# A change to a kernel

A Trainium2 kernel in Tile for eight cores. Each change is traced through the code before it is run; then its result is given, and at the end why.

## The inputs

From the reference program:

~~~python
D_MODEL = 1024
BATCH = 1
SEQ = 256
DEPTH = 1
HGRN_HEADS = 8
HGRN_DK = D_MODEL // HGRN_HEADS
HGRN_DV = D_MODEL // HGRN_HEADS
HGRN_CHUNK = 64
MOBA_HEADS = 8
MOBA_HD = D_MODEL // MOBA_HEADS
MOBA_BLOCK = 256
MOBA_TOPK = 3
MOBA_QCHUNK = 16
ROPE_THETA = 10000.0
D_FF = ((8 * D_MODEL + 3 * 256 - 1) // (3 * 256)) * 256
N_PROJ = 2 * HGRN_HEADS * HGRN_DK + 2 * HGRN_HEADS * HGRN_DV + 3 * MOBA_HEADS * MOBA_HD + 2 * D_MODEL
DN_ALPHA = (2.0 * DEPTH) ** 0.25
DN_BETA = (8.0 * DEPTH) ** -0.25
LN_EPS = 1e-5
RMS_EPS = 1e-6
kernel_name = 'hybrid_hgrn2_moba_deepnorm'
_drawn_inputs = setup_float32
def setup_float32(seed: int = 0) -> dict:
    key = jax.random.key(0)
    ks = jax.random.split(key, 16)
    def nrm(k, shape, scale):
        return jax.random.normal(k, shape, jnp.float32) * scale
    d_a = HGRN_HEADS * HGRN_DV
    d_b = MOBA_HEADS * MOBA_HD
    return {
        'x': nrm(ks[0], (BATCH, SEQ, D_MODEL), 1.0),
        'w_in': nrm(ks[1], (DEPTH, D_MODEL, N_PROJ), D_MODEL ** -0.5),
        'lb_logits': nrm(ks[2], (DEPTH + 1, HGRN_HEADS * HGRN_DK), 0.1),
        'hgrn_norm_w': 1.0 + nrm(ks[3], (DEPTH, d_a), 0.02),
        'w_branch_a': nrm(ks[4], (DEPTH, d_a, D_MODEL), d_a ** -0.5),
        'w_branch_b': nrm(ks[5], (DEPTH, d_b, D_MODEL), d_b ** -0.5),
        'b_gate': nrm(ks[6], (DEPTH, 2 * D_MODEL), 0.1),
        'w_out': nrm(ks[7], (DEPTH, D_MODEL, D_MODEL), D_MODEL ** -0.5 * DN_BETA),
        'ln1_w': 1.0 + nrm(ks[8], (DEPTH, D_MODEL), 0.02),
        'ln1_b': nrm(ks[9], (DEPTH, D_MODEL), 0.02),
        'w_ffn_in': nrm(ks[10], (DEPTH, D_MODEL, 2 * D_FF), D_MODEL ** -0.5),
        'w_ffn_down': nrm(ks[11], (DEPTH, D_FF, D_MODEL), D_FF ** -0.5 * DN_BETA),
        'ln2_w': 1.0 + nrm(ks[12], (DEPTH, D_MODEL), 0.02),
        'ln2_b': nrm(ks[13], (DEPTH, D_MODEL), 0.02),
    }
def setup_float32(seed=0):
    import zlib
    import numpy as np
    out = dict(_drawn_inputs(seed))
    spreads = {}
    factors = {'lb_logits': 8.0,
     'hgrn_norm_w': 24.97,
     'b_gate': 7.994,
     'ln1_w': 2.88,
     'ln1_b': 2.726,
     'ln2_w': 24.012,
     'ln2_b': 22.881,
     'w_branch_b': 3.19}
    for name, (base, spread) in spreads.items():
        noise = np.random.default_rng([zlib.crc32(name.encode()), seed]).standard_normal(out[name].shape)
        drawn = base * np.exp(spread * noise) if base else spread * noise
        out[name] = jnp.asarray(drawn.astype(out[name].dtype))
    for name, factor in factors.items():
        out[name] = (out[name] * factor).astype(out[name].dtype)
    return out
def setup_inputs():
    return {k: jnp.asarray(v).astype(jnp.bfloat16) for k, v in setup_float32(0).items()}
~~~

## The kernel

This version passes the check below. Lines that stand in the diff are not repeated here, as marked.

~~~python
import numpy as np
import ml_dtypes
import concourse.bass as bass
import concourse.tile as tile
from concourse import mybir
BF = mybir.dt.bfloat16
F32 = mybir.dt.float32
A = mybir.AluOpType
AF = mybir.ActivationFunctionType
AX8 = ("core_a", "core_b", "hbm")
GROUP = [list(range(8))]
D = 1024
S = 256
NK = 8
FF = 2816
FC = FF // 8
ALPHA = 2.0 ** 0.25
LN_EPS = 1e-5
RMS_EPS = 1e-6
SCALE = 128 ** -0.5
LB_MIN = 5e-5
def input_shard_spec():
    return {
        "lb_logits": (None, AX8),
        "hgrn_norm_w": (None, AX8),
        "w_branch_a": (None, None, AX8),
        "w_branch_b": (None, None, AX8),
        "w_out": (None, None, AX8),
        "w_ffn_down": (None, AX8, None),
    }
def _rope_tables():
    half = 64
# ... lines 33 to 42 stand in the diff
    out = outs[0]
    rope_d = nc.inline_tensor(_rope_tables(), name="rope_tab")
    bo_d = nc.inline_tensor(_block_ones(), name="blk_ones")
    with tc.sbuf_pool(name="sb", bufs=1) as sb, tc.psum_pool(name="ps", bufs=8) as pp:
        def tl(shape, dt, name):
            return sb.tile(shape, dt, name=name)
# ... lines 49 to 59 stand in the diff
        wt = {}
        def load_group(g):
# ... lines 62 to 109 stand in the diff
                        pattern=[[-1, 128]], channel_multiplier=1)
        mneg = tl([128, 128], BF, "mneg")
        P.memset(mneg[:], 0.0)
        P.affine_select(out=mneg[:], in_=mneg[:], compare_op=A.is_ge, fill=-30000.0, base=0,
                        pattern=[[-1, 128]], channel_multiplier=1)
        m01 = tl([128, 128], BF, "m01")
# ... lines 116 to 126 stand in the diff
        gA = [tl([128, NK, 128], BF, f"gA{h}") for h in H]
        rA = [tl([128, NK, 128], BF, f"rA{h}") for h in H]
        stA = [tl([128, NK, 2], F32, f"stA{h}") for h in H]
        rO = [tl([128, 128], BF, f"rO{h}") for h in H]
        pA = [tl([128, NK, 128], BF, f"pA{h}") for h in H]
        oA = [tl([128, D], BF, f"oA{h}") for h in H]
        shared = [t[:] for l in (yaA, ybA, gA, rA, stA, rO, pA, oA) for t in l]
        with tc.collective(replica_groups=GROUP, shared_outs=shared, sems=16) as cc:
            sems = list(cc.sems)
            def bcast(i, dst, src, **kw):
                inc = cc.remote_dma_broadcast_einops(dst, src, remote_sem=sems[i], **kw)
                cc.wait_inc(sems[i], inc, acquire=[dst])
            xT = tl([128, NK, S], BF, "xT")
            for a in range(2):
                for q in range(2):
                    pt = ps(f"xt{a}{q}", BF)
                    for i in range(4):
                        k = 4 * q + i
                        T.transpose(pt[:, 128 * i:128 * (i + 1)], xn[:, a, 128 * k:128 * (k + 1)], ident[:])
                    dst = xT[:, 4 * q:4 * q + 4, 128 * a:128 * (a + 1)]
                    src = pt[:, 0:512].rearrange("p (k t) -> p k t", k=4)
                    if q == 0:
# ... lines 149 to 176 stand in the diff
            V.tensor_scalar(lt[:, LD], lt[:, LD], 40.0, -40.0, A.min, A.max)
            SC.activation(lt[:, LE], lt[:, LD], AF.Exp)
            SC.activation(lt[:, LP], lt[:, LE], AF.Ln, bias=1.0)
# ... lines 180 to 209 stand in the diff
            M8 = Mc[:].rearrange("p (m u) -> p m u", u=8)
            c4 = lambda o: ca[:, o:o + 8].rearrange("p (m u) -> p m u", u=2)
            c8 = lambda o: ca[:, o:o + 8].rearrange("p (m u) -> p m u", u=4)
            P.tensor_tensor(ca[:, 0:8], M2[:, :, 1], M2[:, :, 0], A.subtract)
            P.tensor_tensor(c4(8), M4[:, :, 1:2].broadcast_to([128, 4, 2]), M4[:, :, 0:2], A.subtract)
            P.tensor_tensor(c4(16), M4[:, :, 2:4], M4[:, :, 1:2].broadcast_to([128, 4, 2]), A.subtract)
            P.tensor_tensor(c8(24), M8[:, :, 3:4].broadcast_to([128, 2, 4]), M8[:, :, 0:4], A.subtract)
            P.tensor_tensor(c8(32), M8[:, :, 4:8], M8[:, :, 3:4].broadcast_to([128, 2, 4]), A.subtract)
            P.tensor_tensor(ca[:, 40:48], Mc[:, 7:8].broadcast_to([128, 8]), Mc[:, 0:8], A.subtract)
# ... lines 219 to 293 stand in the diff
                pt = ps(f"pt{h}", BF)
                for j in range(h + 1):
                    T.transpose(pt[:, 128 * j:128 * (j + 1)], pn[:, 128 * j:128 * (j + 1)], ident[:])
                pT = tl([128, n], BF, f"pT{h}")
                V.tensor_copy(pT[:], pt[:, 0:n])
                y_ps = ps(f"yb{h}")
                for j in range(h + 1):
                    T.matmul(y_ps[:, 0:128], mv[:, j, :], pT[:, 128 * j:128 * (j + 1)],
                             start=(j == 0), stop=(j == h))
                yT = tl([128, 128], BF, f"ybT{h}")
# ... lines 304 to 382 stand in the diff
                for j, (w, y) in enumerate(((wb["w_branch_b"], ybA[h]), (wb["w_branch_a"], yaA[h]))):
                    z = ps(f"z{j}{h}")
# ... lines 385 to 473 stand in the diff
                T.transpose(at[0:96, 256:384], act[:, 256:352], ident[:])
                aT = tl([128, 3, 128], BF, f"actT{h}")
                V.tensor_copy(aT[:, 0:2, :], at[:, 0:256].rearrange("p (f t) -> p f t", f=2))
                SC.activation(aT[0:96, 2, :], at[0:96, 256:384], AF.Copy)
                part = tl([128, D], BF, f"part{h}")
                for n in range(2):
                    dp = ps(f"dp{n}{h}")
                    for f in range(3):
                        kk = 128 if f < 2 else 96
                        T.matmul(dp[:, 0:512], aT[0:kk, f, :], wfd[0:kk, f, 512 * n:512 * (n + 1)],
                                 start=(f == 0), stop=(f == 2))
                    if n == 0:
                        V.tensor_copy(part[:, 0:512], dp[:, 0:512])
                    else:
                        SC.activation(part[:, 512:1024], dp[:, 0:512], AF.Copy)
                bcast(12 + h, pA[h][:], part[:], rearrange="R (S p) (j c) -> S (p j) R c", sizes=dict(j=8))
            def own_x1(h):
                st = tl([128, 2], F32, f"ost{h}")
                cp = tl([128, 128], BF, f"ocp{h}")
                V.tensor_scalar(cp[:], rO[h][:], 1.0, 0.0, A.mult, A.add, accum_out=st[:, 0:1])
                SC.activation(cp[:], rO[h][:], AF.Square, accum_out=st[:, 1:2])
                bp = ps(f"bp{h}")
# ... lines 496 to 508 stand in the diff
                for r in range(NK):
                    T.matmul(yp[:, 0:128], ident[:], pA[h][:, r, :], start=(r == 0), stop=(r == NK - 1))
                z = tl([128, 128], F32, f"z2{h}")
                st = tl([128, 2], F32, f"fst{h}")
                V.scalar_tensor_tensor(z[:], yp[:, 0:128], 1.0, x1s[h][:], A.mult, A.add, accum_out=st[:, 0:1])
                sq = tl([128, 128], BF, f"fsq{h}")
                SC.activation(sq[:], z[:], AF.Square, accum_out=st[:, 1:2])
                bp = ps(f"bp2{h}")
# ... lines 517 to 533 stand in the diff
~~~

## The check

Each version is built for the chip and then run in the instruction-level simulator with its race detector on. The run must end, and the outputs must be finite and agree with the reference within bounds. A version can fail by a data race, a semaphore race, a deadlock, NaN or inf, wrong values, a read of memory that it has not written, or a refusal by the build. The simulator fills memory that was never written with NaN and refuses most reads of bytes that still belong to an earlier tile. Tile gives a tile its slot at its first write; tiles of one tag take their slots in the order in which the code first writes them, while other ready work may be reordered; a deadlock over slots is found when the kernel is built.

## Change 1, to the kernel above

~~~diff
--- before.py
+++ after.py
@@ -33,10 +33,11 @@
     inv = 10000.0 ** (-np.arange(half, dtype=np.float64) / half)
     ang = np.arange(S, dtype=np.float64)[None, :] * inv[:, None]
     c, s = np.cos(ang), np.sin(ang)
-    return np.concatenate([np.concatenate([c, c], 0), np.concatenate([-s, s], 0)], 1).astype(ml_dtypes.bfloat16)
+    t = np.concatenate([np.concatenate([c, c], 0), np.concatenate([s, -s], 0)], 1) * 128 ** -0.25
+    return t.astype(ml_dtypes.bfloat16)
 def _block_ones():
     i = np.arange(128) // 8
-    return (i[:, None] == i[None, :]).astype(np.float32)
+    return (i[:, None] == i[None, :]).astype(np.float32) / 1024
 def kernel(tc: tile.TileContext, ins: dict, outs: list) -> None:
     nc = tc.nc
     V, SC, P, T, SY = nc.vector, nc.scalar, nc.gpsimd, nc.tensor, nc.sync
@@ -49,11 +50,19 @@
         def ps(name, dt=F32):
             n = 512 if dt == F32 else 1024
             return pp.tile([128, n], dt, name=name, tag="ps")
-        SC.preload_act_table_set("natural_log_exp_and_others")
         xn = tl([128, 2, D], BF, "xn")
         xsrc = ins["x"][0].rearrange("(a p) d -> p a d", p=128)
+        vrow = tl([32, 128], BF, "vrow")
+        wz = tl([128, 512], BF, "wz")
+        V.memset(wz[:], 0.0)
+        P.memset(vrow[:], 0.0)
         for a in range(2):
-            SY.dma_start(out=xn[:, a, :], in_=xsrc[:, a, :])
+            SC.dma_start(out=xn[:, a, :], in_=xsrc[:, a, :])
+        SC.preload_act_table_set("natural_log_exp_and_others")
+        SC.dma_start(out=vrow[19:21, :], in_=ins["lb_logits"][:, :])
+        SC.dma_start(out=vrow[0:8, :], in_=ins["ln1_w"][0].rearrange("(r c) -> r c", c=128))
+        SC.dma_start(out=vrow[8:16, :], in_=ins["ln1_b"][0].rearrange("(r c) -> r c", c=128))
+        SC.dma_start(out=vrow[16:17, :], in_=ins["hgrn_norm_w"][:, :])
         pid = SY.partition_id()
         wr = ins["w_in"][0].rearrange("(k p) n -> p k n", p=128)
         G_HQ, G_HF, G_HI, G_HG, G_MQ, G_MK, G_MV, G_GA, G_GB = range(9)
@@ -62,48 +71,45 @@
             t = tl([128, NK, 128], BF, f"w{g}")
             SY.dma_start(out=t[:], in_=wr[:, :, bass.ds(pid * 128 + g * 1024, 128)])
             wt[g] = t
-        for g in (G_HF, G_HQ):
-            load_group(g)
-        vrow = tl([32, 128], BF, "vrow")
-        P.memset(vrow[:], 0.0)
-        SC.dma_start(out=vrow[19:21, :], in_=ins["lb_logits"][:, :])
-        SC.dma_start(out=vrow[0:8, :], in_=ins["ln1_w"][0].rearrange("(r c) -> r c", c=128))
-        SC.dma_start(out=vrow[8:16, :], in_=ins["ln1_b"][0].rearrange("(r c) -> r c", c=128))
-        SC.dma_start(out=vrow[16:17, :], in_=ins["hgrn_norm_w"][:, :])
+        load_group(G_HF)
+        load_group(G_HQ)
         SY.dma_start(out=vrow[17:19, :],
                      in_=ins["b_gate"][0].rearrange("(g n) -> g n", g=2)[:, bass.ds(pid * 128, 128)])
+        SY.dma_start(out=vrow[21:22, :], in_=ins["ln1_w"][:, bass.ds(pid * 128, 128)])
         rope = tl([128, 2, S], BF, "rope")
-        SC.dma_start(out=rope[:], in_=rope_d[:, :].rearrange("p (c t) -> p c t", c=2))
         load_group(G_MK)
+        SY.dma_start(out=rope[:], in_=rope_d[:, :].rearrange("p (c t) -> p c t", c=2))
         load_group(G_MQ)
         load_group(G_HI)
+        load_group(G_HG)
         load_group(G_MV)
-        load_group(G_HG)
-        bo = tl([128, 128], F32, "bo")
-        SC.dma_start(out=bo[:], in_=bo_d[:, :])
         load_group(G_GA)
         load_group(G_GB)
         wb = {}
-        for nm in ("w_branch_a", "w_branch_b", "w_out"):
+        def load_w(nm):
             t = tl([128, NK, 128], BF, nm + "_t")
             SY.dma_start(out=t[:], in_=ins[nm][0].rearrange("(p k) n -> p k n", k=NK))
             wb[nm] = t
+        load_w("w_branch_b")
+        load_w("w_branch_a")
         xown = tl([128, 2, 128], BF, "xown")
         SY.dma_start(out=xown[:], in_=xsrc[:, :, bass.ds(pid * 128, 128)])
+        load_w("w_out")
         wfi = tl([128, NK, 2, FC], BF, "wfi")
         wfsrc = ins["w_ffn_in"][0].rearrange("(k p) n -> p k n", p=128)
-        for j in range(2):
-            for kk in range(2):
+        for kk in range(2):
+            for j in range(2):
                 SY.dma_start(out=wfi[:, 4 * kk:4 * kk + 4, j, :],
                              in_=wfsrc[:, 4 * kk:4 * kk + 4, bass.ds(pid * FC + j * FF, FC)])
         wfd = tl([128, 3, D], BF, "wfd")
         SY.dma_start(out=wfd[:, 0:2, :], in_=ins["w_ffn_down"][0, 0:256].rearrange("(k p) n -> p k n", p=128))
         SY.dma_start(out=wfd[0:96, 2, :], in_=ins["w_ffn_down"][0, 256:352])
+        bo = tl([128, 128], F32, "bo")
+        SY.dma_start(out=bo[:], in_=bo_d[:, :])
         lnv = tl([128, 4, 128], BF, "lnv")
         for i, nm in enumerate(("ln1_w", "ln1_b", "ln2_w", "ln2_b")):
             v = ins[nm][0].rearrange("(j c) -> j c", c=128)
-            for p in range(1):
-                SC.dma_start(out=lnv[:, i, :], in_=v.unsqueeze(0).broadcast_to([16, 8, 128]))
+            SY.dma_start(out=lnv[:, i, :], in_=v.unsqueeze(0).broadcast_to([16, 8, 128]))
         ident = tl([128, 128], BF, "ident")
         P.memset(ident[:], 1.0)
         P.affine_select(out=ident[:], in_=ident[:], compare_op=A.is_equal, fill=0.0, base=0,
@@ -116,11 +122,9 @@
         P.memset(m01[:], 1.0)
         P.affine_select(out=m01[:], in_=m01[:], compare_op=A.is_ge, fill=0.0, base=0,
                         pattern=[[1, 128]], channel_multiplier=-1)
-        zrow = tl([1, 128], BF, "zrow")
-        P.memset(zrow[:], 0.0)
-        eps = tl([128, 2], F32, "eps")
-        P.memset(eps[:, 0:1], RMS_EPS)
-        P.memset(eps[:, 1:2], LN_EPS)
+        zrow = wz[0:1, 0:128]
+        zcol = tl([128, 1], F32, "zcol")
+        P.memset(zcol[:], 0.0)
         H = range(2)
         yaA = [tl([128, NK, 128], BF, f"yaA{h}") for h in H]
         ybA = [tl([128, NK, 128], BF, f"ybA{h}") for h in H]
@@ -149,28 +153,15 @@
                         V.tensor_copy(dst, src)
                     else:
                         SC.activation(dst, src, AF.Copy)
-            def projT(g, name):
-                p = ps(name)
-                for k in range(NK):
-                    T.matmul(p[:, 0:S], wt[g][:, k, :], xT[:, k, :], start=(k == 0), stop=(k == NK - 1))
-                return p
-            def projN(g, name):
-                r = []
-                for h in H:
-                    p = ps(f"{name}{h}")
-                    for k in range(NK):
-                        T.matmul(p[:, 0:128], xT[:, k, 128 * h:128 * (h + 1)], wt[g][:, k, :],
-                                 start=(k == 0), stop=(k == NK - 1))
-                    r.append(p)
-                return r
-            p_hf = projT(G_HF, "p_hf")
-            p_hq = projT(G_HQ, "p_hq")
             pv = ps("pv", BF)
             T.transpose(pv[:, 0:32], vrow[:], ident[0:32, 0:32])
             vcol = tl([128, 32], F32, "vcol")
             V.tensor_copy(vcol[:], pv[:, 0:32])
             vcb = tl([128, 32], BF, "vcb")
-            V.tensor_copy(vcb[:], pv[:, 0:32])
+            P.tensor_copy(vcb[:], vcol[:])
+            vh = tl([128, 8], F32, "vh")
+            P.tensor_scalar(vh[:, 0:6], vcol[:, 16:22], 0.5, None, A.mult)
+            NWH, BGH, W1H = vh[:, 0:1], (vh[:, 1:2], vh[:, 2:3]), vh[:, 5:6]
             lt = tl([128, 8], F32, "lt")
             LD, LE, LP, LB, LBF, L1M = [slice(i, i + 1) for i in range(6)]
             V.tensor_tensor(lt[:, LD], vcol[:, 20:21], vcol[:, 19:20], A.subtract)
@@ -180,30 +171,56 @@
             SC.activation(lt[:, LB], lt[:, LP], AF.Exp, scale=-1.0)
             V.tensor_scalar(lt[:, LBF], lt[:, LB], LB_MIN, None, A.max)
             V.tensor_tensor(lt[:, L1M], lt[:, LD], lt[:, LP], A.subtract)
+            def projT(g, name):
+                p = ps(name)
+                for k in range(NK):
+                    T.matmul(p[:, 0:S], wt[g][:, k, :], xT[:, k, :], start=(k == 0), stop=(k == NK - 1))
+                return p
+            def projN(g, name):
+                p = ps(name)
+                for h in H:
+                    for k in range(NK):
+                        T.matmul(p[:, 128 * h:128 * (h + 1)], xT[:, k, 128 * h:128 * (h + 1)], wt[g][:, k, :],
+                                 start=(k == 0), stop=(k == NK - 1))
+                return p
+            p_hf = projT(G_HF, "p_hf")
             zc = tl([128, S], F32, "zc")
             V.tensor_scalar(zc[:], p_hf[:, 0:S], -40.0, None, A.max)
             Ez = tl([128, S], F32, "Ez")
             SC.activation(Ez[:], zc[:], AF.Exp, scale=-1.0)
+            l2 = tl([128, S], F32, "l2")
+            SC.activation(l2[:], Ez[:], AF.Ln, scale=lt[:, LBF], bias=1.0)
             l1 = tl([128, S], F32, "l1")
             SC.activation(l1[:], Ez[:], AF.Ln, bias=1.0)
-            l2 = tl([128, S], F32, "l2")
-            SC.activation(l2[:], Ez[:], AF.Ln, scale=lt[:, LBF], bias=1.0)
             G = tl([128, S], F32, "G")
             V.tensor_tensor_scan(G[:], l2[:], l1[:], 0.0, A.add, A.subtract)
             w1 = tl([128, S], F32, "w1")
             P.tensor_tensor(w1[:], zc[:], l1[:], A.add)
+            Gv = G[:].rearrange("p (b s) -> p b s", s=16)
+            aC = tl([128, S], F32, "aC")
+            aCv = aC[:].rearrange("p (b s) -> p b s", s=16)
+            V.tensor_tensor(aCv, Gv, Gv[:, :, 7:8].broadcast_to([128, 16, 16]), A.subtract)
+            Mc = tl([128, 16], F32, "Mc")
+            P.tensor_copy(Mc[:], Gv[:, :, 7])
+            kg = tl([128, S], F32, "kg")
+            V.tensor_tensor(kg[:], w1[:], aC[:], A.add)
+            KC = tl([128, S], BF, "KC")
+            SC.activation(KC[:], kg[:], AF.Exp, scale=-1.0, bias=lt[:, L1M])
+            p_hq = projT(G_HQ, "p_hq")
             qc = tl([128, S], F32, "qc")
             V.tensor_scalar(qc[:], p_hq[:, 0:S], -40.0, None, A.max)
             Eq = tl([128, S], F32, "Eq")
             SC.activation(Eq[:], qc[:], AF.Exp, scale=-1.0)
             lq = tl([128, S], F32, "lq")
             SC.activation(lq[:], Eq[:], AF.Ln, bias=1.0)
-            Gv = G[:].rearrange("p (b s) -> p b s", s=16)
-            aC = tl([128, S], F32, "aC")
-            aCv = aC[:].rearrange("p (b s) -> p b s", s=16)
-            V.tensor_tensor(aCv, Gv, Gv[:, :, 7:8].broadcast_to([128, 16, 16]), A.subtract)
-            Mc = tl([128, 16], F32, "Mc")
-            P.tensor_copy(Mc[:], Gv[:, :, 7])
+            sg = tl([128, S], F32, "sg")
+            SC.activation(sg[:], lq[:], AF.Exp, scale=-1.0)
+            Qs = tl([128, S], F32, "Qs")
+            P.tensor_tensor(Qs[:], qc[:], sg[:], A.mult)
+            eq = tl([128, S], F32, "eq")
+            SC.activation(eq[:], aC[:], AF.Exp)
+            QC = tl([128, S], BF, "QC")
+            V.tensor_tensor(QC[:], Qs[:], eq[:], A.mult)
             ca = tl([128, 56], F32, "ca")
             M2 = Mc[:].rearrange("p (m u) -> p m u", u=2)
             M4 = Mc[:].rearrange("p (m u) -> p m u", u=4)
@@ -219,75 +236,102 @@
             P.tensor_tensor(ca[:, 48:56], Mc[:, 8:16], Mc[:, 7:8].broadcast_to([128, 8]), A.subtract)
             cf = tl([128, 56], F32, "cf")
             SC.activation(cf[:], ca[:], AF.Exp)
-            kg = tl([128, S], F32, "kg")
-            V.tensor_tensor(kg[:], w1[:], aC[:], A.add)
-            KC = tl([128, S], BF, "KC")
-            SC.activation(KC[:], kg[:], AF.Exp, scale=-1.0, bias=lt[:, L1M])
-            aq = tl([128, S], F32, "aq")
-            P.tensor_tensor(aq[:], aC[:], lq[:], A.subtract)
-            eq = tl([128, S], F32, "eq")
-            SC.activation(eq[:], aq[:], AF.Exp)
-            QC = tl([128, S], BF, "QC")
-            V.tensor_tensor(QC[:], qc[:], eq[:], A.mult)
             KB = tl([128, 8, 2, 16], BF, "KB")
             KC2 = KC[:].rearrange("p (m u s) -> p m u s", u=2, s=16)
             V.tensor_tensor(KB[:, :, 0, :], KC2[:, :, 0, :],
                             cf[:, 0:8].unsqueeze(2).broadcast_to([128, 8, 16]), A.mult)
-            P.tensor_copy(KB[:, :, 1, :], KC2[:, :, 1, :])
-            def lvl(src, b, first, off, name):
+            V.tensor_copy(KB[:, :, 1, :], KC2[:, :, 1, :])
+            def lvl(src, b, first, off, name, eng=V):
                 n = 128 // b
                 u = b // 16
                 t = tl([128, n, u, 16], BF, name)
                 sv = src[:].rearrange("p (m w u s) -> p m w u s", w=2, u=u, s=16)
-                for m in range(n):
-                    V.tensor_tensor(t[:, m], sv[:, m, 0 if first else 1],
-                                    cf[:, off + m * u:off + (m + 1) * u].unsqueeze(2).broadcast_to([128, u, 16]),
-                                    A.mult)
+                eng.tensor_tensor(t[:], sv[:, :, 0 if first else 1],
+                                  cf[:, off:off + n * u].rearrange("p (m u) -> p m u", u=u)
+                                  .unsqueeze(3).broadcast_to([128, n, u, 16]), A.mult)
                 return t[:].rearrange("p m u s -> p (m u s)")
             K32 = lvl(KC, 32, True, 8, "K32")
             Q32 = lvl(QC, 32, False, 16, "Q32")
             K64 = lvl(KC, 64, True, 24, "K64")
             Q64 = lvl(QC, 64, False, 32, "Q64")
-            K128 = lvl(KC, 128, True, 40, "K128")
-            Q128 = lvl(QC, 128, False, 48, "Q128")
+            K128 = lvl(KC, 128, True, 40, "K128", P)
+            Q128 = lvl(QC, 128, False, 48, "Q128", P)
             KBf = KB[:].rearrange("p m u s -> p m (u s)")
+            SC.preload_act_table_set("exp_and_others")
             def rope_proj(g, name):
                 p = projT(g, "p_" + name)
-                pb = tl([128, S], BF, name + "_b")
-                SC.activation(pb[:], p[:, 0:S], AF.Copy)
                 sw = tl([128, S], BF, name + "_s")
-                pr = ps("pr_" + name)
-                T.matmul(pr[:, 0:S], rotm[:], pb[:], start=True, stop=True)
-                t1 = tl([128, S], BF, name + "_1")
-                V.tensor_tensor(t1[:], pr[:, 0:S], rope[:, 1, :], A.mult)
+                SC.activation(sw[64:128, :], p[0:64, 0:S], AF.Copy)
+                SC.activation(sw[0:64, :], p[64:128, 0:S], AF.Copy)
                 t0 = tl([128, S], BF, name + "_0")
                 V.tensor_tensor(t0[:], p[:, 0:S], rope[:, 0, :], A.mult)
+                t1 = tl([128, S], BF, name + "_1")
+                V.tensor_tensor(t1[:], sw[:], rope[:, 1, :], A.mult)
                 r = tl([128, S], BF, name + "_r")
                 V.tensor_tensor(r[:], t0[:], t1[:], A.add)
                 return r
-            rotm = tl([128, 128], BF, "rotm")
-            P.tensor_copy(rotm[:, 0:64], ident[:, 64:128])
-            P.tensor_copy(rotm[:, 64:128], ident[:, 0:64])
             kr = rope_proj(G_MK, "mk")
             qr = rope_proj(G_MQ, "mq")
             p_hi = projN(G_HI, "p_hi")
             hv = tl([128, 2, 128], BF, "hv")
-            for h in H:
-                SC.activation(hv[:, h, :], p_hi[h][:, 0:128], AF.Copy)
+            V.tensor_copy(hv[:].rearrange("p a b -> p (a b)"), p_hi[:, 0:S])
+            p_hg = projN(G_HG, "p_hg")
+            th = tl([128, S], BF, "hgt")
+            SC.activation(th[:], p_hg[:, 0:S], AF.Tanh, scale=0.5)
+            hgs = tl([128, S], F32, "hgs")
+            V.scalar_tensor_tensor(hgs[:], th[:], 1.0, p_hg[:, 0:S], A.add, A.mult)
+            def hgrn(h):
+                a_ps = ps(f"a{h}")
+                T.matmul(a_ps[:, 0:128], zrow, zrow, start=True, stop=False)
+                for b in range(4):
+                    m = 4 * h + b
+                    t0 = 128 * h + 32 * b
+                    T.matmul(a_ps[32 * b:32 * b + 16, 32 * b:32 * b + 16], KC[:, t0:t0 + 16], QC[:, t0:t0 + 16],
+                             start=False, stop=False)
+                    T.matmul(a_ps[32 * b:32 * b + 32, 32 * b + 16:32 * b + 32], KBf[:, m, :],
+                             QC[:, t0 + 16:t0 + 32], start=False, stop=False)
+                for b in range(2):
+                    o = 32 * (2 * h + b)
+                    T.matmul(a_ps[64 * b:64 * b + 32, 64 * b + 32:64 * b + 64], K32[:, o:o + 32], Q32[:, o:o + 32],
+                             start=False, stop=False)
+                T.matmul(a_ps[0:64, 64:128], K64[:, 64 * h:64 * h + 64], Q64[:, 64 * h:64 * h + 64],
+                         start=False, stop=False)
+                T.matmul(a_ps[:, 0:128], zrow, zrow, start=False, stop=True)
+                aT = tl([128, 128], BF, f"aT{h}")
+                V.tensor_tensor(aT[:], a_ps[:, 0:128], m01[:], A.mult)
+                o_ps = ps(f"o{h}")
+                if h:
+                    a2 = ps("a2")
+                    T.matmul(a2[:, 0:128], K128, Q128, start=True, stop=True)
+                    aT2 = tl([128, 128], BF, "aT2")
+                    SC.activation(aT2[:], a2[:, 0:128], AF.Copy)
+                    T.matmul(o_ps[:, 0:128], aT2[:], hv[:, 0, :], start=True, stop=False)
+                T.matmul(o_ps[:, 0:128], aT[:], hv[:, h, :], start=(h == 0), stop=True)
+                st = tl([128, 4], F32, f"rst{h}")
+                sq = tl([128, 128], BF, f"rsq{h}")
+                SC.activation(sq[:], o_ps[:, 0:128], AF.Square, scale=128 ** -0.5, accum_out=st[:, 0:1])
+                P.tensor_scalar(st[:, 1:2], st[:, 0:1], RMS_EPS, -0.5, A.add, A.pow)
+                y = tl([128, 128], BF, f"ya{h}")
+                V.scalar_tensor_tensor(y[:], o_ps[:, 0:128], st[:, 1:2], hgs[:, 128 * h:128 * (h + 1)],
+                                       A.mult, A.mult)
+                yt = ps(f"yt{h}", BF)
+                T.transpose(yt[:, 0:128], y[:], ident[:])
+                yT = tl([128, 128], BF, f"yaT{h}")
+                V.tensor_scalar(yT[:], yt[:, 0:128], NWH, None, A.mult)
+                bcast(2 * h + 1, yaA[h][:], yT[:], repeat="R (a k) t -> S (R a) k t", sizes=dict(k=8))
+            hgrn(0)
             p_mv = projN(G_MV, "p_mv")
             mv = tl([128, 2, 128], BF, "mv")
-            for h in H:
-                V.tensor_copy(mv[:, h, :], p_mv[h][:, 0:128])
+            SC.activation(mv[:].rearrange("p a b -> p (a b)"), p_mv[:, 0:S], AF.Copy)
             def attention(h):
                 n = 128 * (h + 1)
                 s_ps = ps(f"s{h}")
                 T.matmul(s_ps[:, 0:n], qr[:, 128 * h:128 * (h + 1)], kr[:, 0:n], start=True, stop=False)
                 T.matmul(s_ps[:, n - 128:n], ident[:], mneg[:], start=False, stop=True)
                 sm = tl([128, 4], F32, f"sm{h}")
-                V.reduce_max(sm[:, 0:1], s_ps[:, 0:n], axis=mybir.AxisListType.X)
-                V.tensor_scalar(sm[:, 1:2], sm[:, 0:1], -SCALE, None, A.mult)
+                V.reduce_max(sm[:, 0:1], s_ps[:, 0:n], axis=mybir.AxisListType.X, negate=True)
                 pr = tl([128, n], BF, f"pr{h}")
-                SC.activation(pr[:], s_ps[:, 0:n], AF.Exp, scale=SCALE, bias=sm[:, 1:2], accum_out=sm[:, 2:3])
+                SC.activation(pr[:], s_ps[:, 0:n], AF.Exp, bias=sm[:, 0:1], accum_out=sm[:, 2:3])
                 V.reciprocal(sm[:, 3:4], sm[:, 2:3])
                 pn = tl([128, n], BF, f"pn{h}")
                 V.tensor_scalar(pn[:], pr[:], sm[:, 3:4], None, A.mult)
@@ -304,79 +348,21 @@
                 SC.activation(yT[:], y_ps[:, 0:128], AF.Copy)
                 bcast(2 * h, ybA[h][:], yT[:], repeat="R (a k) t -> S (R a) k t", sizes=dict(k=8))
             attention(0)
-            p_hg = projN(G_HG, "p_hg")
-            hgs = []
-            for h in H:
-                c = tl([128, 128], F32, f"hgc{h}")
-                V.tensor_scalar(c[:], p_hg[h][:, 0:128], -40.0, None, A.max)
-                e = tl([128, 128], F32, f"hge{h}")
-                SC.activation(e[:], c[:], AF.Exp, scale=-1.0)
-                l = tl([128, 128], F32, f"hgl{h}")
-                SC.activation(l[:], e[:], AF.Ln, bias=1.0)
-                g = tl([128, 128], F32, f"hgg{h}")
-                SC.activation(g[:], l[:], AF.Exp, scale=-1.0)
-                o = tl([128, 128], F32, f"hgs{h}")
-                P.tensor_tensor(o[:], c[:], g[:], A.mult)
-                hgs.append(o)
-            def hgrn(h):
-                a_ps = ps(f"a{h}")
-                T.matmul(a_ps[:, 0:128], zrow[:], zrow[:], start=True, stop=False)
-                for b in range(4):
-                    m = 4 * h + b
-                    t0 = 128 * h + 32 * b
-                    T.matmul(a_ps[32 * b:32 * b + 16, 32 * b:32 * b + 16], KC[:, t0:t0 + 16], QC[:, t0:t0 + 16],
-                             start=False, stop=False)
-                    T.matmul(a_ps[32 * b:32 * b + 32, 32 * b + 16:32 * b + 32], KBf[:, m, :],
-                             QC[:, t0 + 16:t0 + 32], start=False, stop=False)
-                for b in range(2):
-                    o = 32 * (2 * h + b)
-                    T.matmul(a_ps[64 * b:64 * b + 32, 64 * b + 32:64 * b + 64], K32[:, o:o + 32], Q32[:, o:o + 32],
-                             start=False, stop=False)
-                T.matmul(a_ps[0:64, 64:128], K64[:, 64 * h:64 * h + 64], Q64[:, 64 * h:64 * h + 64],
-                         start=False, stop=False)
-                T.matmul(a_ps[:, 0:128], zrow[:], zrow[:], start=False, stop=True)
-                aT = tl([128, 128], BF, f"aT{h}")
-                V.tensor_tensor(aT[:], a_ps[:, 0:128], m01[:], A.mult)
-                o_ps = ps(f"o{h}")
-                if h:
-                    a2 = ps("a2")
-                    T.matmul(a2[:, 0:128], K128, Q128, start=True, stop=True)
-                    aT2 = tl([128, 128], BF, "aT2")
-                    SC.activation(aT2[:], a2[:, 0:128], AF.Copy)
-                    T.matmul(o_ps[:, 0:128], aT2[:], hv[:, 0, :], start=True, stop=False)
-                T.matmul(o_ps[:, 0:128], aT[:], hv[:, h, :], start=(h == 0), stop=True)
-                st = tl([128, 4], F32, f"rst{h}")
-                sq = tl([128, 128], BF, f"rsq{h}")
-                SC.activation(sq[:], o_ps[:, 0:128], AF.Square, accum_out=st[:, 0:1])
-                SC.activation(st[:, 1:2], st[:, 0:1], AF.Ln, scale=1.0 / 128, bias=eps[:, 0:1])
-                SC.activation(st[:, 2:3], st[:, 1:2], AF.Exp, scale=-0.5)
-                y = tl([128, 128], BF, f"ya{h}")
-                V.scalar_tensor_tensor(y[:], o_ps[:, 0:128], st[:, 2:3], hgs[h][:], A.mult, A.mult)
-                yt = ps(f"yt{h}", BF)
-                T.transpose(yt[:, 0:128], y[:], ident[:])
-                yT = tl([128, 128], BF, f"yaT{h}")
-                V.tensor_scalar(yT[:], yt[:, 0:128], vcol[:, 16:17], None, A.mult)
-                bcast(2 * h + 1, yaA[h][:], yT[:], repeat="R (a k) t -> S (R a) k t", sizes=dict(k=8))
-            hgrn(0)
+            hgrn(1)
             attention(1)
-            hgrn(1)
             gs = []
             for j, g in enumerate((G_GA, G_GB)):
                 p = projT(g, f"p_g{j}")
-                c = tl([128, S], F32, f"gc{j}")
-                V.tensor_scalar(c[:], p[:, 0:S], vcol[:, 17 + j:18 + j], -40.0, A.add, A.max)
-                e = tl([128, S], F32, f"ge{j}")
-                SC.activation(e[:], c[:], AF.Exp, scale=-1.0)
-                l = tl([128, S], F32, f"gl{j}")
-                SC.activation(l[:], e[:], AF.Ln, bias=1.0)
                 s = tl([128, S], BF, f"gs{j}")
-                SC.activation(s[:], l[:], AF.Exp, scale=-1.0)
+                SC.activation(s[:], p[:, 0:S], AF.Tanh, scale=0.5, bias=BGH[j])
                 gs.append(s)
+            xoa = tl([128, 2, 128], F32, "xoa")
+            P.tensor_scalar(xoa[:], xown[:], ALPHA, None, A.mult)
             pxo = ps("pxo", BF)
             for a in range(2):
                 T.transpose(pxo[:, 128 * a:128 * (a + 1)], xown[:, a, :], ident[:])
-            xoT = tl([128, S], BF, "xoT")
-            V.tensor_copy(xoT[:], pxo[:, 0:S])
+            xoT = tl([128, S], F32, "xoT")
+            V.tensor_scalar(xoT[:], pxo[:, 0:S], vcol[:, 21:22], ALPHA, A.mult, A.mult)
             def merge(h):
                 ts = slice(128 * h, 128 * (h + 1))
                 m = []
@@ -385,89 +371,77 @@
                     for k in range(NK):
                         T.matmul(z[:, 0:128], w[:, k, :], y[:, k, :], start=(k == 0), stop=(k == NK - 1))
                     t = tl([128, 128], BF, f"m{j}{h}")
-                    V.tensor_tensor(t[:], z[:, 0:128], gs[1 - j][:, ts], A.mult)
+                    V.scalar_tensor_tensor(t[:], gs[1 - j][:, ts], 1.0, z[:, 0:128], A.add, A.mult)
                     m.append(t)
                 g = tl([128, 128], BF, f"g{h}")
                 V.tensor_tensor(g[:], m[0][:], m[1][:], A.add)
                 bcast(4 + h, gA[h][:], g[:], repeat="R (a k) t -> S (R a) k t", sizes=dict(k=8))
             merge(0)
             merge(1)
+            wo = wb["w_out"]
+            def mix(h):
+                ts = slice(128 * h, 128 * (h + 1))
+                rp = ps(f"rp{h}")
+                for k in range(NK):
+                    T.matmul(rp[:, 0:128], wo[:, k, :], gA[h][:, k, :], start=(k == 0), stop=(k == NK - 1))
+                rT = tl([128, 128], BF, f"rT{h}")
+                V.scalar_tensor_tensor(rT[:], rp[:, 0:128], W1H, xoT[:, ts], A.mult, A.add)
+                bcast(6 + h, rA[h][:], rT[:], repeat="R p t -> S p R t")
+                rn = ps(f"rn{h}")
+                for k in range(NK):
+                    T.matmul(rn[:, 0:128], gA[h][:, k, :], wo[:, k, :], start=(k == 0), stop=(k == NK - 1))
+                st = tl([128, 2], F32, f"pst{h}")
+                rN = tl([128, 128], BF, f"rN{h}")
+                V.scalar_tensor_tensor(rN[:], rn[:, 0:128], 0.5, xoa[:, h, :], A.mult, A.add,
+                                       accum_out=st[:, 0:1])
+                sq = tl([128, 128], BF, f"rnsq{h}")
+                SC.activation(sq[:], rN[:], AF.Square, accum_out=st[:, 1:2])
+                bcast(8 + h, stA[h][:], st[:], repeat="R p f -> S p R f")
+                bcast(10 + h, rO[h][:], rN[:], rearrange="R (S p) c -> S (p R) c")
+            mix(0)
             cd = tl([2, 2, FC], BF, "cd")
             for j in range(2):
                 pc = ps(f"pc{j}")
                 for k in range(NK):
                     T.matmul(pc[0:2, 0:FC], vcb[:, k:k + 9:8], wfi[:, k, j, :], start=(k == 0), stop=(k == NK - 1))
                 SC.activation(cd[:, j, :], pc[0:2, 0:FC], AF.Copy)
-            wo = wb["w_out"]
-            xw = tl([128, S], F32, "xw")
-            w1a = tl([128, 8], F32, "w1a")
-            def mix(h):
-                ts = slice(128 * h, 128 * (h + 1))
-                rp = ps(f"rp{h}")
-                for k in range(NK):
-                    T.matmul(rp[:, 0:128], wo[:, k, :], gA[h][:, k, :], start=(k == 0), stop=(k == NK - 1))
-                rT = tl([128, 128], BF, f"rT{h}")
-                V.scalar_tensor_tensor(rT[:], xoT[:, ts], ALPHA, rp[:, 0:128], A.mult, A.add)
-                bcast(6 + h, rA[h][:], rT[:], repeat="R p t -> S p R t")
-                rn = ps(f"rn{h}")
-                for k in range(NK):
-                    T.matmul(rn[:, 0:128], gA[h][:, k, :], wo[:, k, :], start=(k == 0), stop=(k == NK - 1))
-                st = tl([128, 2], F32, f"pst{h}")
-                rN = tl([128, 128], BF, f"rN{h}")
-                V.scalar_tensor_tensor(rN[:], xown[:, h, :], ALPHA, rn[:, 0:128], A.mult, A.add,
-                                       accum_out=st[:, 0:1])
-                sq = tl([128, 128], BF, f"rnsq{h}")
-                SC.activation(sq[:], rN[:], AF.Square, accum_out=st[:, 1:2])
-                bcast(8 + h, stA[h][:], st[:], repeat="R p f -> S p R f")
-                bcast(10 + h, rO[h][:], rN[:], rearrange="R (S p) c -> S (p R) c")
-            mix(0)
             mix(1)
-            wfs = tl([128, NK, 2, FC], BF, "wfs")
-            for k in range(NK):
-                V.tensor_scalar(wfs[:, k], wfi[:, k], vcol[:, k:k + 1], None, A.mult)
-            def ln_stats(src, name, want_std=False):
-                o = tl([128, 8], F32, name)
-                V.tensor_scalar(o[:, 0:1], src[:, 0:1], -1.0 / D, None, A.mult)
-                V.tensor_tensor(o[:, 1:2], o[:, 0:1], o[:, 0:1], A.mult)
-                V.scalar_tensor_tensor(o[:, 2:3], src[:, 1:2], 1.0 / D, o[:, 1:2], A.mult, A.subtract)
-                V.tensor_scalar(o[:, 2:3], o[:, 2:3], 0.0, None, A.max)
-                SC.activation(o[:, 3:4], o[:, 2:3], AF.Ln, bias=eps[:, 1:2])
-                SC.activation(o[:, 4:5], o[:, 3:4], AF.Exp, scale=-0.5)
-                if want_std:
-                    SC.activation(o[:, 5:6], o[:, 3:4], AF.Exp, scale=0.5)
-                return o
+            SC.preload_act_table_set("silu_and_others")
+            def ln_stats(m, ex2, o):
+                V.scalar_tensor_tensor(o[:, 0:1], m, -1.0, m, A.mult, A.mult)
+                V.scalar_tensor_tensor(o[:, 1:2], ex2, o[:, 0:1], zcol[:], A.add, A.max)
+                P.tensor_scalar(o[:, 2:3], o[:, 1:2], LN_EPS, -0.5, A.add, A.pow)
             x1s = []
-            def ffn_in(h):
+            FF1 = {}
+            def ffn_stats(h):
                 stt = tl([128, 2], F32, f"stt{h}")
                 V.tensor_reduce(stt[:], stA[h][:].rearrange("p r f -> p f r"), axis=mybir.AxisListType.X, op=A.add)
-                o = ln_stats(stt, f"ln1{h}", True)
+                V.tensor_scalar(stt[:], stt[:], 1.0 / D, None, A.mult)
+                o = tl([128, 8], F32, f"ln1{h}")
+                ln_stats(stt[:, 0:1], stt[:, 1:2], o)
                 ms = tl([128, 2], BF, f"ms{h}")
-                V.tensor_copy(ms[:, 0:1], o[:, 0:1])
-                V.tensor_copy(ms[:, 1:2], o[:, 5:6])
+                V.tensor_scalar(ms[:, 0:1], stt[:, 0:1], -1.0, None, A.mult)
+                P.tensor_scalar(ms[:, 1:2], o[:, 1:2], LN_EPS, 0.5, A.add, A.pow)
                 mp = ps(f"mp{h}", BF)
                 T.transpose(mp[0:2, 0:128], ms[:], ident[:])
                 mt = tl([2, 128], BF, f"mt{h}")
                 V.tensor_copy(mt[:], mp[0:2, 0:128])
+                return o, mt
+            def ffn_mm(h):
                 hp = [ps(f"h{j}{h}") for j in range(2)]
                 for k in range(NK):
                     for j in range(2):
-                        T.matmul(hp[j][:, 0:FC], rA[h][:, k, :], wfs[:, k, j, :], start=(k == 0), stop=False)
+                        T.matmul(hp[j][:, 0:FC], rA[h][:, k, :], wfi[:, k, j, :], start=(k == 0), stop=False)
+                o, mt = ffn_stats(h)
                 for j in range(2):
                     T.matmul(hp[j][:, 0:FC], mt[:], cd[:, j, :], start=False, stop=True)
-                hs = tl([128, 2], F32, f"hs{h}")
-                V.tensor_tensor(hs[:, 1:2], o[:, 4:5], o[:, 4:5], A.mult)
-                gc = tl([128, FC], F32, f"fg{h}")
-                V.tensor_scalar(gc[:], hp[0][:, 0:FC], o[:, 4:5], -40.0, A.mult, A.max)
-                e = tl([128, FC], F32, f"fe{h}")
-                SC.activation(e[:], gc[:], AF.Exp, scale=-1.0)
-                l = tl([128, FC], F32, f"fl{h}")
-                SC.activation(l[:], e[:], AF.Ln, bias=1.0)
+                FF1[h] = hp, o
+            def ffn_act(h):
+                hp, o = FF1[h]
                 s = tl([128, FC], BF, f"fs{h}")
-                SC.activation(s[:], l[:], AF.Exp, scale=-1.0)
-                u = tl([128, FC], F32, f"fu{h}")
-                V.scalar_tensor_tensor(u[:], hp[1][:, 0:FC], o[:, 4:5], gc[:], A.mult, A.mult)
+                SC.activation(s[:], hp[0][:, 0:FC], AF.Silu, scale=o[:, 2:3])
                 act = tl([128, FC], BF, f"act{h}")
-                V.tensor_tensor(act[:], u[:], s[:], A.mult)
+                V.scalar_tensor_tensor(act[:], hp[1][:, 0:FC], o[:, 2:3], s[:], A.mult, A.mult)
                 at = ps(f"at{h}", BF)
                 T.transpose(at[:, 0:128], act[:, 0:128], ident[:])
                 T.transpose(at[:, 128:256], act[:, 128:256], ident[:])
@@ -496,13 +470,13 @@
                 T.matmul(bp[:, 0:2], bo[:], st[:], start=True, stop=True)
                 sts = tl([128, 2], F32, f"osts{h}")
                 V.tensor_copy(sts[:], bp[:, 0:2])
-                o = ln_stats(sts, f"oln{h}")
+                o = tl([128, 8], F32, f"oln{h}")
+                ln_stats(sts[:, 0:1], sts[:, 1:2], o)
                 t = tl([128, 128], F32, f"x1n{h}")
-                V.tensor_scalar(t[:], rO[h][:], o[:, 0:1], o[:, 4:5], A.add, A.mult)
-                V.tensor_tensor(t[:], t[:], lnv[:, 0, :], A.mult)
-                V.tensor_tensor(t[:], t[:], lnv[:, 1, :], A.add)
+                V.scalar_tensor_tensor(t[:], rO[h][:], sts[:, 0:1], lnv[:, 0, :], A.subtract, A.mult)
+                V.scalar_tensor_tensor(t[:], t[:], o[:, 2:3], lnv[:, 1, :], A.mult, A.add)
                 res = tl([128, 128], F32, f"res{h}")
-                V.tensor_scalar(res[:], t[:], ALPHA, None, A.mult)
+                P.tensor_scalar(res[:], t[:], ALPHA, None, A.mult)
                 x1s.append(res)
             def final(h):
                 yp = ps(f"yp{h}")
@@ -517,17 +491,19 @@
                 T.matmul(bp[:, 0:2], bo[:], st[:], start=True, stop=True)
                 sts = tl([128, 2], F32, f"fsts{h}")
                 V.tensor_copy(sts[:], bp[:, 0:2])
-                o = ln_stats(sts, f"fln{h}")
+                o = tl([128, 8], F32, f"fln{h}")
+                ln_stats(sts[:, 0:1], sts[:, 1:2], o)
                 t = tl([128, 128], F32, f"fo{h}")
-                V.tensor_scalar(t[:], z[:], o[:, 0:1], o[:, 4:5], A.add, A.mult)
-                V.tensor_tensor(t[:], t[:], lnv[:, 2, :], A.mult)
+                V.scalar_tensor_tensor(t[:], z[:], sts[:, 0:1], lnv[:, 2, :], A.subtract, A.mult)
                 ob = tl([128, 128], BF, f"fob{h}")
-                V.tensor_tensor(ob[:], t[:], lnv[:, 3, :], A.add)
+                V.scalar_tensor_tensor(ob[:], t[:], o[:, 2:3], lnv[:, 3, :], A.mult, A.add)
                 bcast(14 + h, oA[h][:], ob[:], repeat="R (p j) c -> S (R p) (j c)", sizes=dict(j=8))
                 SY.dma_start(out=out[0, 128 * h:128 * (h + 1), :], in_=oA[h][:])
-            ffn_in(0)
+            ffn_mm(0)
+            ffn_act(0)
+            ffn_mm(1)
+            ffn_act(1)
             own_x1(0)
-            ffn_in(1)
             own_x1(1)
             final(0)
             final(1)
~~~

### Trace

**Step 1: the hunks, in order.**
1. Tables: the second rope half changes from `[-s, s]` to `[s, -s]`, and both halves gain `128 ** -0.25`. `_block_ones` is divided by 1024.
2. Loads: `vrow` and `wz` move up, `vrow[21:22]` is added, many loads change queue or place, and `bo` and `lnv` move to SY.
3. Constants: `zrow` becomes a slice of `wz`, `eps` goes, `zcol` comes.
4. `vcol` moves before the projections; `vh` holds halves of columns 16 to 21. `projN` uses one bank for both halves.
5. HGRN gates: new order, with `Qs` and `eq` split. `lvl` becomes one instruction each.
6. `rope_proj` swaps halves with two ACT copies instead of a matmul by `rotm`.
7. `p_hg` uses Tanh; `hgrn` uses pow on GpSimd; softmax loses `SCALE`.
8. The gates use Tanh, with factors of one half in `mix`. `wfs` goes and `ln1_w` is folded into `rT`.
9. `ln_stats`, the FFN and the final stage are rewritten with Silu and pow.

**Step 2: `vrow` bytes.** `P.memset(vrow[:], 0.0)` is written in the code before every row load: 0:8 ln1_w, 8:16 ln1_b, 16 norm, 17:19 b_gate, 19:21 logits, 21 the own slice of ln1_w. Rows 22 to 31 hold zeros. Tile orders these overlapping writes and the transpose `pv[:, 0:32]`. In `vh`, index 0 is norm/2, 1 and 2 are b_gate/2, and 5 is ln1_w/2. `NWH, BGH, W1H` take exactly 0, 1:3 and 5. All new GpSimd operands here are SBUF; `vcb` reads `vcol`, not `pv`.

**Step 3: `projN` sharing a bank.** Does `start` for h=1 damage h=0? The group h=0 runs k=0..7 into columns 0:128 and ends. Then h=1, k=0 clears the bank's written bits. The PSUM page of the Trainium skill says that such a clear removes bits, not data, and h=0 gets no further matmul. Columns 0:128 survive, and 128:256 overwrite and then accumulate.

**Step 4: HGRN values.** `Qs` is qc·exp(-lq) = qc·sigmoid(qc), and `QC` multiplies by exp(aC); before, it was qc·exp(aC−lq). The products agree. Could exp(aC) overflow? Decay per step is at least `LB_MIN`, about −9.9 in the log; seven or eight steps give about 79, and exp(79) is near 2e34, within fp32.

For `lvl` at b=32: n=4, u=2, and `sv` is m=4, w=2, u=2, s=16, product 256. Indexing w leaves [128,4,2,16], matching `cf[:, 8:16]` as (4,2). At b=64: n=2, u=4. At b=128: n=1, u=8, `cf[:, 40:48]`. All shapes agree.

**Step 5: rope.** Do the swap and the new signs still agree? The removed matmul had `rotm[:, 0:64] = ident[:, 64:128]`, so output row m<64 was p[m+64]: a plain half swap, with no sign. It met `[-s, s]`, giving row m: c·p[m] − s·p[m+64], and row m+64: c·p[m+64] + s·p[m].

The new code writes `sw[64:128, :]` from `p[0:64, 0:S]` and `sw[0:64, :]` from `p[64:128, 0:S]`. This is the same swap, again without sign. Then `V.tensor_tensor(t1[:], sw[:], rope[:, 1, :], A.mult)` uses the table after the swap.

Row 0 now gets +s·p[64], and row 64 gets −s·p[0]. At t=1 and frequency index 0, s = 0.841 and c = 0.540: row 0 was 0.540·p[0] − 0.841·p[64] and is now 0.540·p[0] + 0.841·p[64], apart from the scale. `[s, -s]` would suit a multiply made before the swap, but here the swap comes first.

**Step 6: does the inverse rotation cancel in the scores?** Both `kr` and `qr` pass through this function. A pair rotated by −θt on both sides gives qᵀR(t_q − t_k)k, where the reference needs qᵀR(t_k − t_q)k. The cosine part is equal. The cross part, sin((t_q−t_k)θ)·(q₁k₂−q₂k₁), changes sign. It vanishes only for t_q = t_k. So every query past t=0 has wrong scores at its earlier keys.

For high frequencies the cross part is as large as the cosine part. The scores have spread near 1 after scaling, so softmax weights move substantially. The result goes through `mv`, `ybA` and `w_branch_b`, whose input factor is 3.19, into the merged residual. No later line undoes it.

**Step 7: the remaining attention lines.** The table scale 128^-0.25 on q and k multiplies to 128^-0.5, so removing `SCALE` is right. The bias is the negated maximum. The mask −30000 still drives exp to zero. Every row has its diagonal, so the sum is positive and nothing becomes NaN.

**Step 8: factors of two.** `hgs` is (tanh+1)·p, twice silu; `NWH` halves it. Square with scale 128^-0.5 accumulates the mean, and pow −0.5 gives the inverse root. In `merge` each term is twice sigmoid times z; `mix` uses `W1H` for `rT` and 0.5 for `rN`. `xoT` carries ln1_w·ALPHA, so `rT` is ln1_w times the residual, which replaces `wfs`.

**Step 9: norms and FFN.** `o0` is −m², `o1` is max(ex2 − m², 0), and `o2` is (var+eps)^-0.5. For `own_x1`, `bo`/1024 gives means directly; for `ffn_stats`, `stt` is divided by D. `ms` carries −m and std against `cd`; scaling by rstd restores the norm. `zcol` is written by a memset before use. Each vector instruction has at most one PSUM tensor input, as the PSUM page requires: `gs` with `z`, `s` with `hp[1]`, `xoT` with `rp`.

**Step 10: slots and tables.** With eight PSUM slots, `ffn_mm` holds two `hp` tiles and then takes one `mp`; `hp` is released by `ffn_act` before `ffn_mm(1)` ends. No cycle appears. Whether the builder accepts pow on GpSimd and `negate=True` is not stated in the Trainium skill; the operands are in SBUF for the former and of ordinary shape for the latter. No Exp follows the Silu preload in the printed lines.

**Step 11: weighing.** The sign reversal in the rope table is certain on every schedule and yields finite numbers. No race, wait or refusal is shown elsewhere. The forecast is that the run finishes with finite outputs and fails the comparison through the attention branch; the residual doubt is how loose the bounds are.

Verdict before the run: it gives wrong values (chance of passing: 4 in 100).

### Result

The version was refused by the build.

~~~text
AssertionError: tensor_scalar on nc.gpsimd: op0=add and op1=pow must each be one of bypass, add, subtract, mult, max, min, is_equal, is_gt, is_ge, is_le, is_lt, the Pool engine's TENSOR_SCALAR op set (neuron-cc: NCC_IXCG966 "Instruction engine check failed (Pool)"; a bit-vector op pair is a Vector-engine-only form there, NCC_IBIR766). not_equal and the bit-vector ops run on nc.vector.tensor_scalar; divide, pow, mod and abs_max on neither engine's tensor_scalar
~~~

## Trying a fix

The message refuses a `tensor_scalar` on `nc.gpsimd` with op0=add and op1=pow, and says that pow is on neither engine's `tensor_scalar`, so moving it to `V` is no cure. Change 1 wrote that pair in `hgrn` (RMS_EPS, -0.5), in `ln_stats` (LN_EPS, -0.5) and for `ms[:, 1:2]` (LN_EPS, 0.5). Step 10 left the question open. The repair can supply (v+eps)^-0.5 and (v+eps)^0.5 by other operations: Ln with the eps column as bias, then Exp with scale -0.5 or 0.5, the form the passing kernel used. It brings the `eps` tile back. `ms` can reuse the logarithm in `o[:, 3:4]`. Behind the refusal stands the separate fault of step 5: `[s, -s]` meets `sw` after its swap, so the table's sign order returns to `[-s, s]` with the 128 ** -0.25 factor kept.

~~~diff
--- before.py
+++ after.py
@@ -34,5 +34,5 @@
     ang = np.arange(S, dtype=np.float64)[None, :] * inv[:, None]
     c, s = np.cos(ang), np.sin(ang)
-    t = np.concatenate([np.concatenate([c, c], 0), np.concatenate([s, -s], 0)], 1) * 128 ** -0.25
+    t = np.concatenate([np.concatenate([c, c], 0), np.concatenate([-s, s], 0)], 1) * 128 ** -0.25
     return t.astype(ml_dtypes.bfloat16)
 def _block_ones():
@@ -126,4 +126,7 @@
         zcol = tl([128, 1], F32, "zcol")
         P.memset(zcol[:], 0.0)
+        eps = tl([128, 2], F32, "eps")
+        P.memset(eps[:, 0:1], RMS_EPS)
+        P.memset(eps[:, 1:2], LN_EPS)
         H = range(2)
         yaA = [tl([128, NK, 128], BF, f"yaA{h}") for h in H]
@@ -311,5 +314,6 @@
                 sq = tl([128, 128], BF, f"rsq{h}")
                 SC.activation(sq[:], o_ps[:, 0:128], AF.Square, scale=128 ** -0.5, accum_out=st[:, 0:1])
-                P.tensor_scalar(st[:, 1:2], st[:, 0:1], RMS_EPS, -0.5, A.add, A.pow)
+                SC.activation(st[:, 2:3], st[:, 0:1], AF.Ln, bias=eps[:, 0:1])
+                SC.activation(st[:, 1:2], st[:, 2:3], AF.Exp, scale=-0.5)
                 y = tl([128, 128], BF, f"ya{h}")
                 V.scalar_tensor_tensor(y[:], o_ps[:, 0:128], st[:, 1:2], hgs[:, 128 * h:128 * (h + 1)],
@@ -411,5 +415,6 @@
                 V.scalar_tensor_tensor(o[:, 0:1], m, -1.0, m, A.mult, A.mult)
                 V.scalar_tensor_tensor(o[:, 1:2], ex2, o[:, 0:1], zcol[:], A.add, A.max)
-                P.tensor_scalar(o[:, 2:3], o[:, 1:2], LN_EPS, -0.5, A.add, A.pow)
+                SC.activation(o[:, 3:4], o[:, 1:2], AF.Ln, bias=eps[:, 1:2])
+                SC.activation(o[:, 2:3], o[:, 3:4], AF.Exp, scale=-0.5)
             x1s = []
             FF1 = {}
@@ -422,5 +427,5 @@
                 ms = tl([128, 2], BF, f"ms{h}")
                 V.tensor_scalar(ms[:, 0:1], stt[:, 0:1], -1.0, None, A.mult)
-                P.tensor_scalar(ms[:, 1:2], o[:, 1:2], LN_EPS, 0.5, A.add, A.pow)
+                SC.activation(ms[:, 1:2], o[:, 3:4], AF.Exp, scale=0.5)
                 mp = ps(f"mp{h}", BF)
                 T.transpose(mp[0:2, 0:128], ms[:], ident[:])
~~~

No pow remains in the printed lines, and Ln with an eps bias followed by Exp is the form that passed before. The mean is already in `st[:, 0:1]`, so Ln needs no further scale. Columns 2 of `st` and 3 of `o` are free. The restored tile is two fp32 columns. The remaining risk is that Ln and Exp now fall between Tanh and Silu, which relies on table loads being placed for them, or that another new form such as `negate=True` is refused. Chance of passing: 80 in 100.

The patched version passed the check.

The run confirms that the version without `pow` builds and agrees with the reference; it was not run on a chip. The patch cures the fault for the check. It gives up GpSimd powers in three places, where ScalarE again does `Ln` and `Exp`. The forecast's "Ln and Exp now fall between Tanh and Silu" is incomplete: those of `own_x1` and `final` are written after both Silu calls. The `[-s, s]` hunk was not run alone.

## Why change 1 failed

The deciding rule is in the message: GpSimd's `tensor_scalar` takes operations from a short list, and where the operands lie does not widen it. Before the change ScalarE's `Ln` and `Exp` gave these roots, so no `pow` reached the build.

A second rule concerns values. The reversed rope table would rotate both q and k the wrong way, and the inverse rotations do not cancel in a score. No run tested that alone.

On a chip. The build refuses this version, so no program exists and nothing reaches a chip.

The trace in hindsight. Step 10 named the place and dropped it: "Whether the builder accepts pow on GpSimd and `negate=True` is not stated", closed on "the operands are in SBUF". Legal memory was taken for a legal operation. The printed diff showed `A.pow` as a newly introduced operation on a newly chosen engine, while the other added `P.tensor_scalar` lines use only `A.mult`. The list itself came with the message, after the trace, so the printed code supported an open build risk, to be met ahead of any value fault. Step 11's "No race, wait or refusal is shown elsewhere" therefore did not settle the build. Its forecast that the run finishes with finite outputs was false, and the verdict of wrong values named the wrong kind of failure.

Steps 5 and 6 traced the sign reversal through the code, but a refused build never reaches values.

Step 1 says that `wz` moves up, but the kernel before the change has no `wz`: it is a new tile.

Step 4 counts "seven or eight steps" for exp(aC). The rise before index 7 is at most seven steps, about 69; the eight-step 79 belongs to `KC`.

To carry over. When a change puts an operation into a `tensor_scalar`, check each of its two operations against the set that the engine accepts for that instruction. SBUF operands do not make `pow` legal in GpSimd's `tensor_scalar`, and by the message VectorE's `tensor_scalar` does not take it either. Rank an open question of build legality ahead of a value fault found in the code, because the build is met first.
